# A change to a kernel

A Trainium2 kernel in raw Bass. Each change is traced through the code before it is run; then its result is given, and at the end why.

## The inputs

From the reference program:

~~~python
D_MODEL = 2048
BATCH = 1
SEQ = 256
DEPTH = 2
DEC_BATCH = 8
DEC_SEQ = 1
PAST_LEN = 1024
PAGE_SIZE = 128
CONV_CH = 1024
CONV_WIDTH = 31
CONV_STATE = CONV_WIDTH - 1
MLA_HEADS = 8
QK_NOPE = 128
QK_ROPE = 64
V_DIM = 128
MLA_WIDTH = MLA_HEADS * V_DIM
Q_LORA = 512
KV_LORA = 256
MLA_SCALE = (QK_NOPE + QK_ROPE) ** -0.5
ROPE_BASE = 10000.0
Q_BLOCK = 128
MIX_WIDTH = CONV_CH + MLA_WIDTH
IN_SPLITS = (CONV_CH, CONV_CH, CONV_CH, Q_LORA, KV_LORA, QK_ROPE, MLA_WIDTH)
IN_COLS = 3 * CONV_CH + Q_LORA + KV_LORA + QK_ROPE + MLA_WIDTH
N_MEM = 256
MEM_HEADS = 4
MEM_HEAD_DIM = 128
MEM_WIDTH = MEM_HEADS * MEM_HEAD_DIM
MEM_SCALE = MEM_HEAD_DIM ** -0.5
EPS = 1e-6
kernel_name = "hymba_conformer_mla_memxattn_step"
~~~

The reference program's inputs, by name, type and shape:

~~~text
x_prompt: float32 [1, 256, 2048]
x_sample: float32 [8, 1, 2048]
mem_prompt: float32 [1, 256, 2048]
cache_kv_latent: float32 [80, 2, 128, 256]
cache_k_rope: float32 [80, 2, 128, 64]
state_conv: float32 [8, 2, 30, 1024]
cache_mem_k: float32 [8, 2, 256, 4, 128]
cache_mem_v: float32 [8, 2, 256, 4, 128]
page_table: int32 [8, 8]
norm_mix_pre: float32 [2, 2048]
w_in: float32 [2, 2048, 4928]
conv_w: float32 [2, 31, 1024]
conv_b: float32 [2, 1024]
conv_ln_g: float32 [2, 1024]
conv_ln_b: float32 [2, 1024]
q_norm_g: float32 [2, 512]
w_uq: float32 [2, 512, 8, 192]
kv_norm_g: float32 [2, 256]
w_uk: float32 [2, 256, 8, 128]
w_uv: float32 [2, 256, 8, 128]
w_out: float32 [2, 2048, 2048]
norm_mix_post: float32 [2, 2048]
norm_x_pre: float32 [2, 2048]
norm_mem: float32 [2, 2048]
w_xq: float32 [2, 2048, 4, 128]
w_mk: float32 [2, 2048, 4, 128]
w_mv: float32 [2, 2048, 4, 128]
w_xo: float32 [2, 4, 128, 2048]
norm_x_post: float32 [2, 2048]
~~~

## The kernel

This version passes the check below. Parts that the changes do not touch are left out, as marked.

~~~python
import numpy as np
import concourse.bass as bass
from concourse import mybir
F32 = mybir.dt.float32
F32R = mybir.dt.float32r
I32 = mybir.dt.int32
ALU = mybir.AluOpType
ACT = mybir.ActivationFunctionType
AX = mybir.AxisListType.X
ds = bass.ds
P = 128
D = 2048
KC = D // P
TP = 256
NB = 8
T = TP + NB
# ... lines 17 to 31 left out
COL_KV = COL_Q + QL
COL_KPE = COL_KV + KVL
COL_GM = COL_KPE + DR
G_MIX, G_POST, G_XPRE, G_MEM, G_XPOST, C_B, LN_G, LN_B, G_Q, G_KV = 0, 16, 32, 48, 64, 80, 88, 96, 104, 108
NPAR = 110
NU = 72
NG = 84
U_KPE, U_HEAD, U_MK, U_OUT, U_MV, U_XQ, U_XO = 6, 8, 40, 44, 60, 64, 68
NST = 2
CHAIN_LAYER = 339
class Count:
    def __init__(self, nc, name, n, first=0):
        self.sem, self.n, self.first = nc.alloc_semaphore(name), n, first
    def at(self, l, k):
        return l * self.n + (k + self.first)
class Chain:
    def __init__(self, nc, eng, name, n):
        self.eng, self.sem, self.n, self.k, self.l = eng, nc.alloc_semaphore(name), n, 0, 0
    def step(self, ins):
        ins.then_inc(self.sem, 1)
        self.k += 1
        return self.k
    def wait(self, k=None):
        self.eng.wait_ge(self.sem, self.l * self.n + (self.k if k is None else k))
NP = NB // 2
PR = 32 + NB
QUADS, NCH = NB // 4, 8
PP = 2
KEYS = PP * PAGE
def build(nc, A, O):
    def sb(name, shape, dt=F32):
        return nc.alloc_sbuf_tensor(name, shape, dt)
    xT = sb("xT", [P, KC, T])
    whi = sb("whi", [P, 2, D], F32R)
    wlo = sb("wlo", [P, 2, D], F32R)
    stage = sb("stage", [P, NST, D])
    ident = sb("ident", [P, P])
    ones = sb("ones", [P, P])
    fold = sb("fold", [P, P])
    epsv = sb("epsv", [P, 1])
    cosT = sb("cosT", [P, T])
    sinT = sb("sinT", [P, T])
    cmask = sb("cmask", [P, 384])
    dmask = sb("dmask", [P, QUADS * NB])
    ptab = sb("ptab", [1, NB * NPAGE], I32)
    parall = sb("parall", [P, L, NPAR])
    lnh = sb("lnh", [P, 16])
    cwall = sb("cwall", [P, L, CC * CW])
    stdS = sb("stdS", [P, T])
    rs = sb("rs", [P, T])
    sqs = sb("sqs", [P, T])
    rowq = sb("rowq", [P, 8])
    rowr = sb("rowr", [P, 8])
    kvT = sb("kvT", [P, 2, T])
    kpeT = sb("kpeT", [P, T])
    cnew = sb("cnew", [NB, KVL])
    kpn = sb("kpn", [NB, DR])
    QLt = sb("QLt", [P, 2, NB, H])
    QPt = sb("QPt", [P, NB, H])
    OL = sb("OL", [P, 2, H, NB])
    SGD = sb("SGD", [P, H, NB])
    UT = sb("UT", [P, CC, CS + NB])
    uext = sb("uext", [P, CS + T])
    sm = sb("sm", [P, 16])
    smD = sb("smD", [P, 2, 8])
    ABYTES = KC * T * 4
    BASE = (nc.sbuf_base + 31) // 32 * 32
    def at(name, shape, off, dt=F32):
        n = int(np.prod(shape[1:])) * 4
        assert BASE + off + n <= nc.sbuf_usable_end, (name, BASE + off + n - nc.sbuf_usable_end)
        return nc.alloc_sbuf_tensor_at(name, shape, dt, offset=BASE + off)
    A0, A1, B0, B1, W = 0, ABYTES, 2 * ABYTES, 3 * ABYTES, 4 * ABYTES
    M = W + 42016
    HALF = ABYTES // 2
    Ahi = at("Ahi", [P, KC, T], A0, F32R)
    Alo = at("Alo", [P, KC, T], A1, F32R)
    Bhi = at("Bhi", [P, KC, T], B0, F32R)
    Blo = at("Blo", [P, KC, T], B1, F32R)
    xN = at("xN", [P, 2, D], B0)
    xsN = at("xsN", [NB, D], B1)
# ... lines 112 to 118 stand in the diff
    ysN = at("ysN", [NB, D], A0 + 16384)
    convY = at("convY", [P, CC, T], B0)
    sgc = at("sgc", [P, CC, T], B1)
    sqq = at("sqq", [P, 6, T], B0 + HALF)
    kvO = at("kvO", [P, 2, KVL], B0 + HALF + 6 * T * 4)
    ctxN = at("ctxN", [120, 2, CONV_CH], B1 + HALF)
    convctx = at("convctx", [P, CC, NB, CS], W)
    wuqN = at("wuqN", [P, 4, 2, DN], W + 7680)
    wuqR = at("wuqR", [P, 4, 2 * DR], W + 11776)
    wuk = at("wuk", [P, 2, 2, DN], W + 13824)
    qT = at("qT", [P, 4, T], W + 15872)
    a2 = at("a2", [P, T], W + 20096)
    tb = at("tb", [P, T], W + 21152)
    acc = [at(f"acc{e}", [P, TP], W + 22208 + 1024 * e) for e in range(2)]
    tg = at("tg", [P, T], W + 25376)
    g2 = at("g2", [P, T], W + 26432)
    sg = at("sg", [P, T], W + 27488)
    mf = at("mf", [P, TP], W + 40992)
    qnS = at("qnS", [P, T], W + 28672)
    qpr = at("qpr", [P, T], W + 29728)
    qsw = at("qsw", [P, T], W + 30784)
    kvS = at("kvS", [P, 512], W + 31840)
    sS = at("sS", [P, 384], W + 33888)
    pTS = at("pTS", [P, 384], W + 35424)
    wukT = [at(f"wukT{g}", [P, 256], o) for g, o in enumerate((W + 36960, W + 24256, B1 + 15 * T * 4, B0 + 15 * T * 4))]
    qlS = at("qlS", [96 + NB, KVL], W + 36960)
    qn8 = at("qn8", [P, 4, NB], W + 28544)
    kpO = at("kpO", [P, 2, DR], W + 29184)
    wuv = at("wuv", [P, 2, 2, DV], W + 38496)
    CPO = ((W, W + 4096), (W + 10240, W + 14336), (M, M + 8704))
    KRO = (W + 8192, W + 18432, M + 4096)
    cp = [[at(f"cp{e}_{pp}", [P, 4, KVL], CPO[e][pp]) for pp in range(PP)] for e in range(3)]
    kr = [at(f"kr{e}", [P, PP, 4, DR], KRO[e]) for e in range(3)]
    KT = at("KT", [P, 2, 4, KEYS], W + 30336)
    KTr = at("KTr", [P, 2, KEYS], W + 38528)
    sD = at("sD", [P, KEYS + NB], W + 40960)
    dred = at("dred", [P, CC, NB], W + 40576)
    wuvD = [at(f"wuvD{c}", [P, H * DV], CPO[2][c]) for c in range(2)]
    mfd = at("mfd", [P, H, NB], W + 34496)
    uT = at("uT", [CS + NB, CONV_CH], W + 20480)
    lnS = [at(f"lnS{c}", [P, T], W + 20480 + 1056 * c) for c in range(CC)]
    lnq = [at(f"lnq{e}", [P, 4, T], W + (24704, 20480)[e]) for e in range(2)]
    mkT = at("mkT", [P, MH, NM], M + 12800)
    pD = at("pD", [P, KEYS + P], M + 6144)
    oR = at("oR", [P, KVL], M + 7680)
    yg = at("yg", [P, KC, T], W)
    HFX = [at(f"HFX{e}", [P, CC, T], (B0, B1)[e]) for e in range(2)]
    rsx = at("rsx", [P, T], W + 24320)
    sqt = at("sqt", [P, 4, T], W + 21120)
    ssq = at("ssq", [P, T], W + 25344)
    mvN = at("mvN", [P, 2, MH, MD], W + 29440)
    mvT = at("mvT", [P, 2, NM], W + 33536)
    mkN = at("mkN", [P, 2, 2, MD], W + 35584)
    qX = at("qX", [P, MH, T], W + 16896)
    R = 96 + NB
    KTO = (W + 21120, W + 25216, M + 4096, M + 8192, A0, A0 + 4096, A0 + 8192, A0 + 12288)
    Kt = [at(f"Kt{b}", [P, 2, MH * MD], KTO[b]) for b in range(NB)]
    KTs = [at(f"KTs{e}", [P, MH, NM], A0 + 16384 + 4096 * e) for e in range(2)]
    sX = [at(f"sX{e}", [P, 2, NM], A0 + 24576 + 2048 * e) for e in range(2)]
    pX = [at(f"pX{e}", [P, 2, TP], A0 + 28672 + 2048 * e) for e in range(2)]
    Vt = [at(f"Vt{b}", [P, 2, MH * MD], (B0, B1)[b // 3] + MH * T * 4 + 4096 * (b % 3)) for b in range(6)]
    Vt += [at("Vt6", [P, 2, MH * MD], M), Kt[4]]
    qm = at("qm", [P, MH, NB, NB], W)
    pm = at("pm", [P, 2, MH, NB, NB], W + 4352)
    dX = at("dX", [R, NM], W + 8192)
    doX = at("doX", [R, MD], W + 9216)
    XOhi = at("XOhi", [P, MH, T], B0, F32R)
    XOlo = at("XOlo", [P, MH, T], B1, F32R)
    def bank(name):
        return nc.alloc_psum_tensor(name, [P, 512], F32)
    U = [bank("U0"), bank("U1")]
    ST = bank("ST")
    HAB = nc.alloc_psum_tensor("HAB", [P, 1024], F32)
    HA, HB = HAB[:, 0:512], HAB[:, 512:1024]
    HC, HD, HE = (bank(n) for n in ("HC", "HD", "HE"))
    allbanks = [U[0], U[1], ST, HA, HB, HC, HD, HE]
    def S(name):
        return nc.alloc_semaphore(name)
    credited = []
    def C(name, n, first=1, natural=False):
# ... lines 199 to 213 left out
    mem_sq, mem_scl, taps_mm, taps_ev = S("mem_sq"), S("mem_scl"), S("taps_mm"), S("taps_ev")
# ... lines 215 to 234 left out
    pT_mm, pT_ev, att_mm, mf_rdy, mhi, mlo = (C(n, H) for n in ("pT_mm", "pT_ev", "att_mm", "mf_rdy", "mhi", "mlo"))
# ... lines 236 to 410 left out
    def _(pool):
# ... lines 412 to 418 left out
        for l in range(L):
# ... lines 420 to 445 left out
            for i in range(3):
                if i < 2:
                    wait_apart(pool, unit_done.sem, unit_done.at(l, U_HEAD + 2 + 2 * i))
                    pool.dma_start(memN[i][:, :], A["mem_prompt"].rearrange("a (t p) d -> p (a t) d", p=P)[:, i, :]
# ... lines 450 to 502 left out
    def _(pe):
# ... lines 504 to 549 left out
        for l in range(L):
# ... lines 551 to 796 left out
            def memory_columns(r):
# ... lines 798 to 801 left out
                for c in range(2):
                    k = 2 * r + c
                    for t in range(2):
                        o = c * NM + t * P
                        last = tr(U[r % 2][:, o:o + P], memN[t][:, k * P:(k + 1) * P], ident[:, :])
# ... lines 807 to 1120 left out
    def _(act):
        A_ = nc.scalar.activation
        def copy(out, in_, scale=1.0):
            return A_(out, in_, ACT.Copy, scale=scale)
# ... lines 1125 to 1138 left out
        def row_squares(t):
# ... lines 1140 to 1147 left out
            A_(junk[0:r, :], src, ACT.Square, accum_out=rowq[0:r, t:t + 1]).then_inc(row_sq, 1)
        def root(stat_k, l, n, scale):
            act.wait_ge(stat.sem, stat_k)
            act.wait_ge(rsq.sem, n)
            A_(stdS[:, :], ST[:, 0:T], ACT.Sqrt, scale=scale, bias=epsv[:, 0:1]).then_inc(std.sem, 1)
        def scaled_root(l, r, scale):
            act.wait_ge(sv_rdy.sem, sv_rdy.at(l, r))
            A_(stdS[:, :], stdS[:, :], ACT.Sqrt, scale=scale, bias=epsv[:, 0:1]).then_inc(std.sem, 1)
# ... lines 1156 to 1159 left out
        for l in range(L):
            def hi(u, par2, part=None, half=None, ll=l, first=None):
# ... lines 1162 to 1165 left out
                if half is not None:
                    w = slice(half * D // 2, (half + 1) * D // 2)
# ... lines 1168 to 1209 left out
            else:
                for q in range(4):
                    act.wait_ge(x_upd.sem, x_upd.at(l, q - 3))
                    raw_upper(0, q, Ahi, G_MIX, par)
                    A_(yg[:, 4 * q:4 * q + 4, :], xT[:, 4 * q:4 * q + 4, :], ACT.Square).then_inc(sq_rdy.sem, 1)
                    if q == 1:
                        hi(1, 1)
            for j in range(6):
# ... lines 1218 to 1226 left out
                A_(sqq[:, j, :], U[j % 2][:, 0:T], ACT.Square).then_inc(u_evac.sem, 2 if j == 5 else 1)
                if l == 0 and j == 0:
                    row_squares(2)
                    act.wait_ge(row_sq, 3)
                    A_(rowq[:, 4:7], rowq[:, 0:3], ACT.Sqrt, scale=1.0 / D, bias=epsv[:, 0:1]).then_inc(row_sq, 1)
                if l == 0 and j == 1:
                    act.wait_ge(stat.sem, stat.at(0, 1))
                    copy(rsx[:, :], ST[:, 0:T]).then_inc(std.sem, 1)
                if l and j == 0:
                    partial(l, 1)
                    root(stat.at(l, 1), l, rsq.at(l, 0), 1.0 / (32 * D))
                if j == 2:
                    scaled_root(l, 1, 1.0 / KVL)
                if j == 4:
                    act.wait_ge(kvt_mm.sem, kvt_mm.at(l, 1))
                    copy(kvO[:, :, :].rearrange("p t r -> p (t r)"), HE[:, :]).then_inc(kvt_ev.sem, 1)
            step(6, 6)
            normed_upper(0)
            hi(8, 8)
            partial(l, 2)
            normed_upper(1)
            step(7, 7)
            copy(tg[:, :], HE[:, 0:T]).then_inc(u_evac.sem, 1)
            normed_upper(2)
            normed_upper(3)
            hi(9, 9)
            act.wait_ge(kvt_mm.sem, kvt_mm.at(l, 2))
            copy(qpr[:, :], HE[:, 0:T])
            for r in range(4):
                ins = copy(qsw[32 * (r ^ 1):32 * (r ^ 1) + 32, :], HE[32 * r:32 * r + 32, 0:T])
            ins.then_inc(kvt_ev.sem, 1)
            def up_copies(h):
                act.wait_ge(wkT_mm.sem, wkT_mm.at(l, h + 1))
                if h % 4 == 0:
                    act.wait_ge(ql_mm.sem, ql_mm.at(l, h // 2))
                elif h == 3:
                    act.wait_ge(st_lat, l * 64 + 16)
                copy(wukT[h % 4][:, :], HD[:, 0:256]).then_inc(wkT_ev.sem, 1)
                if h % 2 == 0:
                    act.wait_ge(qp_mm.sem, qp_mm.at(l, h // 2 + 1))
                    copy(qpr[:, :], HB[:, 0:T])
                    for r in range(4):
                        ins = copy(qsw[32 * (r ^ 1):32 * (r ^ 1) + 32, :], HB[32 * r:32 * r + 32, 0:T])
                    ins.then_inc(qp_ev.sem, 1)
                act.wait_ge(qn_mm.sem, qn_mm.at(l, h + 1))
                copy(qn8[:, h % 4, :], HA[:, TP:T])
                copy(qnS[:, :], HA[:, 0:T]).then_inc(qn_ev.sem, 1)
                act.wait_ge(kv_mm.sem, kv_mm.at(l, h + 1))
                copy(kvS[:, :], HC[:, :]).then_inc(kv_ev.sem, 1)
            def glu_halves(u, h, n):
                if n == 0:
                    act.wait_ge(glu.sem, glu.at(l, h))
                    copy(a2[:, :], U[0][:, 0:T], 0.5).then_inc(u_evac.sem, 1)
                else:
                    A_(tb[:, :], U[1][:, 0:T], ACT.Tanh, scale=0.5).then_inc(u_evac.sem, 1)
            def gate_halves(h, n):
                if n == 0:
                    act.wait_ge(sgm_done.sem, sgm_done.at(l, h))
                else:
                    act.wait_ge(sgc_done.sem, sgc_done.at(l, h + 1))
                A_(tg[:, :], U[n][:, 0:T], ACT.Tanh, scale=0.5)
                copy(g2[:, :], U[n][:, 0:T], 0.5).then_inc(u_evac.sem, 1)
            def head_exps(h):
                act.wait_ge(m_rdy.sem, m_rdy.at(l, 2 * h + 1))
                A_(sS[:, 0:P], sS[:, 0:P], ACT.Exp, scale=SCALE, bias=sm[:, 2:3], accum_out=sm[:, 4:5])
                A_(sS[:, P:384], sS[:, P:384], ACT.Exp, scale=SCALE, bias=sm[:, 3:4], accum_out=sm[:, 5:6]
                   ).then_inc(ex_rdy.sem, 1)
            def head_norms(h):
                act.wait_ge(m_rdy.sem, m_rdy.at(l, 2 * h + 2))
                copy(sS[:, 0:P], sS[:, 0:P], sm[:, 6:7])
                copy(sS[:, P:384], sS[:, P:384], sm[:, 7:8]).then_inc(p_rdy.sem, 1)
            def turn_copies(h):
                act.wait_ge(pT_mm.sem, pT_mm.at(l, h + 1))
                copy(pTS[:, :], HE[:, 0:384]).then_inc(pT_ev.sem, 1)
            def head_upper(h):
                act.wait_ge(mf_rdy.sem, mf_rdy.at(l, h + 1))
                act.wait_ge(st_lat, l * 64 + 16)
                copy(Bhi[:, h + CC, 0:TP], mf[:, :]).then_inc(mhi.sem, 1)
            step(U_HEAD, 0)
            hi(U_HEAD + 2, 0)
            glu_halves(U_HEAD, 0, 0)
            scaled_root(l, 2, 1.0 / (32 * QL))
            for q in range(4):
                act.wait_ge(ctx_mm.sem, ctx_mm.at(l, q + 1))
# ... lines 1311 to 1325 stand in the diff
            hi(U_HEAD + 3, 1)
            glu_halves(U_HEAD + 1, 0, 1)
            for h in range(H - 1):
                u = U_HEAD + 2 + 4 * h
                step(u, 0)
                hi(u + 2, 0)
                glu_halves(u, h + 1, 0)
                up_copies(h)
                if l == 0:
                    memory_squares(h)
                step(u + 1, 1)
                hi(u + 3, 1)
                glu_halves(u + 1, h + 1, 1)
                head_exps(h)
                head_norms(h)
                step(u + 2, 2)
                hi(u + 4, 0)
                gate_halves(h, 0)
                turn_copies(h)
                step(u + 3, 3)
                hi(u + 5, 1)
                gate_halves(h, 1)
                head_upper(h)
            def kt_evac(n, k):
                if k == 0:
                    act.wait_ge(ds_mm.sem, ds_mm.at(l, n))
                act.wait_ge(kt_mm.sem, kt_mm.at(l, 5 * n + k + 1))
                bk = kt_bank(n, k)
                if k < 4:
                    ins = copy(KT[:, k // 2, :, (k % 2) * P:(k % 2 + 1) * P], bk[:, :].rearrange("p (j n) -> p j n", n=P))
                else:
                    ins = copy(KTr[:, :, :], bk[:, :].rearrange("p (a n) -> p a n", n=KEYS))
                ins.then_inc(kt_act.sem, 1)
            def d_exp(n):
                e, g = n % 2, n % 4
                act.wait_ge(dm_rdy.sem, dm_rdy.at(l, n + 1))
                act.wait_ge(dpT_mm.sem, dpT_mm.at(l, n))
                ins = A_(sD[:, 0:KEYS], HC[:, 0:KEYS], ACT.Exp, scale=SCALE, bias=smD[:, e, 2:3], accum_out=smD[:, e, 3:4])
                if g == 0:
                    ins = A_(sD[:, KEYS:KEYS + NB], sD[:, KEYS:KEYS + NB], ACT.Exp, scale=SCALE, bias=smD[:, e, 2:3],
                             accum_out=smD[:, e, 4:5])
                ins.then_inc(dex.sem, 1)
            def d_alpha(n):
                if n % 4:
                    e = n % 2
                    A_(smD[:, e, 5:6], smD[:, 1 - e, 6:7], ACT.Exp, scale=SCALE, bias=smD[:, e, 2:3])
            def mem_upper(r):
                act.wait_ge(mn_mm.sem, mn_mm.at(l, r + 1))
                for c in range(2):
                    k = 2 * r + c
                    A_(Ahi[:, k, 0:NM], U[r % 2][:, c * NM:(c + 1) * NM], ACT.Copy,
                       scale=par[:, G_MEM + k:G_MEM + k + 1]).then_inc(mn_hi.sem, 1)
            def ln_scale(c):
                A_(lnS[c][:, :], convY[:, c, :], ACT.Tanh, scale=lnh[:, c:c + 1], bias=lnh[:, 8 + c:9 + c])
                A_(convY[:, c, :], convY[:, c, :], ACT.Identity, scale=lnh[:, c:c + 1], bias=lnh[:, 8 + c:9 + c]
                   ).then_inc(ln_act.sem, 1)
            def ln_upper(c):
                act.wait_ge(ln_f.sem, ln_f.at(l, c + 1))
                copy(Bhi[:, c, :], lnS[c][:, :]).then_inc(ln_hi.sem, 1)
            def mk_unit(s):
                step(U_MK + s, s)
                copy(mkT[:, s, :], U[s % 2][:, 0:NM]).then_inc(u_evac.sem, 1)
            def new_columns(q):
                act.wait_ge(ut_mm.sem, ut_mm.at(l, q + 1))
                copy(uT[:, 512 * q:512 * (q + 1)], (ST, HB)[q][0:CS + NB, :]).then_inc(ut_ev.sem, 1)
            def squares(half):
                if half == 0:
                    act.wait_ge(yc_rdy.sem, yc_rdy.at(l, 1))
                else:
                    act.wait_ge(st_conv, l * 32 + 32)
                A_(lnq[half][:, :, :], convY[:, 4 * half:4 * half + 4, :], ACT.Square).then_inc(ycsq.sem, 1)
            up_copies(H - 1)
            step(U_MK - 2, 0)
            hi(U_MK, 0)
            gate_halves(H - 1, 0)
            head_exps(H - 1)
            act.wait_ge(conv_done.sem, conv_done.at(l, H))
            new_columns(0)
            new_columns(1)
            head_norms(H - 1)
# ... lines 1406 to 1499 left out
            def root_table(n):
                act.wait_ge(std.sem, std.at(l, n))
                A_(sm[:, 12:13], epsv[:, 0:1], ACT.Sqrt)
# ... lines 1503 to 1505 left out
            def block_out(half, m, gain):
# ... lines 1507 to 1509 left out
                if m == 15:
                    A_(sqt[:, 3, :], bk, ACT.Square).then_inc(sq_last.sem, 1)
                    copy(yg[:, m, :], bk, par[:, gain + m:gain + m + 1]).then_inc(u_evac.sem, 1)
                else:
                    copy(yg[:, m, :], bk, par[:, gain + m:gain + m + 1])
                    A_(sqt[:, m % 4, :], bk, ACT.Square).then_inc(u_evac.sem, 1)
# ... lines 1516 to 1530 left out
            root(stat.at(l, 6), l, rsq.at(l, 4), 1.0 / D)
            for s in range(4):
# ... lines 1533 to 1542 left out
                A_(yg[:, 4 * s:4 * s + 4, :], xT[:, 4 * s:4 * s + 4, :], ACT.Square).then_inc(sq_rdy.sem, 1)
# ... lines 1544 to 1547 left out
            def x_probs(h):
# ... lines 1549 to 1551 left out
                for t in range(2):
                    ins = A_(sX[h % 2][:, t, :], (HA, HB)[h % 2][:, t * NM:(t + 1) * NM], ACT.Exp, scale=MSCALE,
                             bias=sm[:, 2 + t:3 + t], accum_out=sm[:, 4 + t:5 + t])
# ... lines 1555 to 1563 left out
            for h in range(MH):
# ... lines 1565 to 1569 left out
                if h == 0:
                    root(stat.at(l, 7), l, rsq.at(l, 5), 1.0 / (32 * D))
# ... lines 1572 to 1598 left out
            A_(dX[:, :], ST[0:R, 0:NM], ACT.Exp, scale=MSCALE, bias=sm[0:R, 8:9], accum_out=sm[0:R, 9:10]
# ... lines 1600 to 1622 left out
            if l < L - 1:
                root(stat.at(l, 8), l, rsq.at(l, 6), 1.0 / D)
        act.wait_ge(stat.sem, stat.at(L - 1, 8))
        act.wait_ge(rsq.sem, rsq.at(L - 1, 6))
        A_(stdS[:, 0:2 + NB], ST[:, 0:2 + NB], ACT.Sqrt, scale=1.0 / D, bias=epsv[:, 0:1]).then_inc(std.sem, 1)
# ... lines 1628 to 1631 left out
    def _(dve):
# ... lines 1633 to 1636 left out
        V.memset(rowq[:, :], 1.0)
# ... lines 1638 to 1646 left out
        for l in range(L):
# ... lines 1648 to 1710 left out
            for j in range(6):
# ... lines 1712 to 1714 left out
                if l == 0 and j == 0:
                    dve.wait_ge(row_sq, 4)
                    V.reciprocal(rowr[:, 0:3], rowq[:, 4:7]).then_inc(row_r, 1)
# ... lines 1718 to 1763 left out
            def memory_rows(t):
                if l == 0 and t == 0:
                    dve.wait_ge(mem_sq, 3)
                    V.reciprocal(rowr[:, 0:2], rowq[:, 4:6]).then_inc(row_r, 1)
                    dve.wait_ge(row_r, 2)
                dve.wait_ge(mem_row, 32 * l + 32)
                ins = V.tensor_scalar(memN[t][:, :], memN[t][:, :], rowr[:, t:t + 1], None, ALU.mult)
# ... lines 1771 to 2089 left out
            V.tensor_tensor(wlo[:, 0, 0:D // 2], stage[:, 0, 0:D // 2], whi[:, 0, 0:D // 2].bitcast(F32), ALU.subtract
                            ).then_inc(mfd_lo.sem, 1)
            dve.wait_ge(split_hi.sem, split_hi.at(l, U_OUT + 3))
            V.tensor_tensor(wlo[:, 0, D // 2:D], stage[:, 0, D // 2:D], whi[:, 0, D // 2:D].bitcast(F32), ALU.subtract
# ... lines 2094 to 2234 left out
_OUTS = [("yp", (1, TP, D)), ("ys", (NB, 1, D)), ("latp", (1, L, TP, KVL)), ("kpep", (1, L, TP, DR)),
# ... lines 2236 to 2268 left out
~~~

## The check

Each version is built for the chip and then run in the instruction-level simulator with its race detector on. The run must end, and the outputs must be finite and agree with the reference within bounds. A version can fail by a data race, a semaphore race, a deadlock, NaN or inf, wrong values, a read of memory that it has not written, or a refusal by the build. The simulator fills memory that was never written with NaN and refuses most reads of bytes that still belong to an earlier tile.

## Change 1, to the kernel above

~~~diff
--- before.py
+++ after.py
@@ -112,7 +112,7 @@
     memN = [at(f"memN{t}", [P, D], M + 4 * D * t) for t in range(2)]
     diag = at("diag", [P, T], W + 40960)
     junk = nc.alloc_sbuf_tensor_at("junk", [P, D], mybir.dt.bfloat16, offset=BASE + W)
-    junkM = nc.alloc_sbuf_tensor_at("junkM", [P, D], mybir.dt.bfloat16, offset=BASE + B0 + HALF + 2 * T * 4)
+    junkM = nc.alloc_sbuf_tensor_at("junkM", [P, D], mybir.dt.bfloat16, offset=BASE + B0 + HALF + 3 * T * 4)
     prow = at("prow", [NPAR, L, P], B1 + 8192)
     cwN = [at(f"cwN{e}", [CW, CONV_CH], W + (20096, 33888)[e]) for e in range(L)]
     yR = [at(f"yR{t}", [P, D], (M, A0 + 4096)[t]) for t in range(2)]
@@ -1311,15 +1311,15 @@
                 copy(convctx[:, 2 * q:2 * q + 2, :, :].rearrange("p c b s -> p (c b s)"),
                      (HA, HB, HC, HD)[q][:, 0:480]).then_inc(ctx_ev.sem, 1)
             def memory_squares(h):
-                if h == 1:
+                if h == 2:
                     act.wait_ge(row_sq, 4)
                     act.wait_ge(stat.sem, stat.at(0, 3))
                     act.wait_ge(mem_row, 32)
-                if h == 2:
+                if h == 3:
                     act.wait_ge(mem_sq, 1)
-                if h in (1, 2):
-                    A_(junkM[:, :], memN[h - 1][:, :], ACT.Square, accum_out=rowq[:, h - 1:h]).then_inc(mem_sq, 1)
-                if h == 3:
+                if h in (2, 3):
+                    A_(junkM[:, :], memN[h - 2][:, :], ACT.Square, accum_out=rowq[:, h - 2:h - 1]).then_inc(mem_sq, 1)
+                if h == 4:
                     act.wait_ge(mem_sq, 2)
                     A_(rowq[:, 4:6], rowq[:, 0:2], ACT.Sqrt, scale=1.0 / D, bias=epsv[:, 0:1]).then_inc(mem_sq, 1)
             step(U_HEAD + 1, 1)
~~~

### Trace

1. The hunks.
   - `junkM` moves from `B0 + HALF + 2 * T * 4` to `B0 + HALF + 3 * T * 4`.
   - `memory_squares` moves one head later. Its waits on `row_sq`, `stat`, `mem_row` go from h=1 to h=2, and `mem_sq, 1` goes from h=2 to h=3.
   - The squares of `memN[0]`, `memN[1]` run at h=2, 3 and still fill `rowq` columns 0 and 1.
   - The root into `rowq[:, 4:6]` moves from h=3 to h=4.

2. Bytes. T=264, so a row is 1056 bytes, ABYTES=16896 and HALF=8448. `junkM` is 2048 bf16, or 4096 bytes. It was at B0+10560..14656 and is now at B0+11616..15712. It is SBUF, evenly aligned and inside the B0 arena, which ends at 16896.

3. Neighbours there are as follows.
   - `convY` ends at B0+8448 and is clear.
   - `sqq` rows 0..5 cover 8448..14784. The new range overlaps rows 3..5.
   - `kvO` covers 14784..16832. The old range stopped short of it; the new one overlaps 928 bytes.
   - `wukT[3]` starts at 15840 and is clear by 128 bytes.
   - `Bhi[:, h + CC, :]` for head h is at 8448+1056h. The new range covers heads 3 to 6.

4. Is `sqq` still being read? The first square comes after `act.wait_ge(stat.sem, stat.at(0, 3))`, the same wait as before the change, and rows 3..5 were overlapped before as well. The producer of that count is left out, but no new `sqq` row is exposed.

5. Is the junk written over finished head rows? ACT's order at h=2 is `up_copies(2)`, square 0, then `head_upper(2)`, which writes row 10 at 10560..11616, just below the new start. At h=3 square 1 comes before `head_upper(3)`, which writes row 11 at 11616. So square 1 cannot clobber row 10 or lower, and with the old offset it would have hit row 10. The offset and the head shift agree. `head_upper(3)` follows square 1 on ACT, whose queue is strict FIFO. Before it, ACT also waits for `m_rdy` and `mf_rdy`. At h=4 `act.wait_ge(mem_sq, 2)` waits for completion.

6. Can the store of `kvO` still be reading when the junk lands at 14784..15712? That is the new overlap. `kvO` is written by ACT at j=4, and a DMA outside the printed lines stores it. At h=0 `head_upper(0)` does `act.wait_ge(st_lat, l * 64 + 16)`, and at h=1 again. Both stand on ACT's queue before `memory_squares(2)`. The same threshold is what releases `head_upper(6)`, whose row 14 is 14784..15808, exactly the first half of `kvO`, and `wukT[3]`, which covers its second half. Those writers show that a count of 16 is the release used for this buffer. The store line itself is left out. For layer 0 the threshold is 16, met before h=2. The ACT write of `kvO` is separated too: its store must have waited for `kvt_ev`.

7. Does every branch still run? H is 8, so `for h in range(H - 1)` gives h=0..6, and `memory_squares` is called for l=0 at each. h=2 brings `mem_sq` to 1, h=3 to 2, h=4 to 3. Columns: h=2 gives 0:1, h=3 gives 1:2, as `rowr[:, 0:2]` from `rowq[:, 4:6]` needs. `rowq` columns 4:6 were last read by the reciprocal of `rowr[:, 0:3]` after `row_sq` 4, a reader far earlier. The order of that reader against the later root is only loosened by more time.

8. Is `memN` present and intact? `mem_row` 32 covers two loads of 16, gated by `unit_done` counts 10 and 12, both of which ACT's steps have passed by the end of h=0. Waiting for them at h=2 closes no cycle. The overwriting of `memN[t]` is done by DVE's `memory_rows`, which waits for `mem_sq` 3, so a later square cannot read scaled rows.

9. Does DVE reach `dve.wait_ge(mem_sq, 3)` too early? ACT now supplies 3 at h=4, after `up_copies(4)` and after `head_upper(3)`, which needs `mf_rdy` for head 3. If DVE called `memory_rows(0)` before finishing head 3, ACT and DVE would wait on each other. The calls of `memory_rows` are left out. If they stand at head 4 or later, or after the heads, the wait is met: ACT's step at h=4 comes before `head_exps(4)`, and needs from DVE only work around splits and the earlier head. The printed lines show no cycle.

10. Further readers: `memory_columns` on PE turns `memN`, and `mem_upper` on ACT comes after the head loop, so ACT's h=4 lies well before. Layer 1 makes no squares; `rowr` persists.

11. Weighing. The riskiest new access is `junkM` over `kvO`, closed by `act.wait_ge(st_lat, l * 64 + 16)` in `head_upper(0)`. Against head rows, offset and head number match. The open risk is a hang at the unseen DVE call; no printed line shows it. The forecast is a pass.

Verdict before the run: it passes the check (chance of passing: 73 in 100).

### Result

The version passed the check. It also gave the right result on a Trainium2 chip.

## Why change 1 passed

A near version failed with a data race:

~~~text
RaceCondition: Single-core race (core 0)
WRITE(junkM_59) without proper synchronization with prior op READ(Bhi_51) which is DVE instruction #254, but this WRITE is only synchronized with DVE instructions through #253.
Prior Instruction I-15553 : DVE TensorTensor wait:S[mhi]>=4 out=[dt.float32r@Blo_52_set+2640:[[4224, 128], [1, 256]]] in=[dt.float32@mf_83_set:[[256, 128], [1, 256]], dt.float32@Bhi_51_set+2640:[[4224, 128], [1, 256]]] op=AluOpType.subtract  update:S[mlo]++1
[cut]
~~~

From that version to this one:

~~~diff
--- before.py
+++ after.py
@@ -113,5 +113,5 @@
     diag = at("diag", [P, T], W + 40960)
     junk = nc.alloc_sbuf_tensor_at("junk", [P, D], mybir.dt.bfloat16, offset=BASE + W)
-    junkM = nc.alloc_sbuf_tensor_at("junkM", [P, D], mybir.dt.bfloat16, offset=BASE + B0 + HALF + 2 * T * 4)
+    junkM = nc.alloc_sbuf_tensor_at("junkM", [P, D], mybir.dt.bfloat16, offset=BASE + B0 + HALF + 3 * T * 4)
     prow = at("prow", [NPAR, L, P], B1 + 8192)
     cwN = [at(f"cwN{e}", [CW, CONV_CH], W + (20096, 33888)[e]) for e in range(L)]
~~~

`junkM` holds 4096 bytes. A `Bhi` row is T * 4 = 1056 bytes, and head h owns row h + 8. `memory_squares(3)` now runs after `head_upper(2)`, so rows 8 to 10 may already hold finished heads. With `3 * T * 4` the scratch starts at B0+11616, which is row 11. ACT writes that row in `head_upper(3)`, behind the square on the same queue.

With `2 * T * 4` the scratch starts at B0+10560, or element 2640, which is row 10. The message shows that element: DVE reads `Bhi_51_set+2640` in the subtract that makes `Blo` for head 2, and ACT's `junkM_59` write is ordered only through DVE #253, while the read is #254. The write is the second square, at h=3: the read is of head 2's row, which `head_upper(2)` writes, and the first square precedes `head_upper(2)` on ACT's queue. The lines between the two versions change only the offset.

Before the change, both squares preceded `head_upper(2)`, which protected row 10 under the old offset. The deciding rule comes from the code and the message: the scratch must start above every head row already written. Waiting for DVE alone would still leave junk in row 10's upper half (not run).

The trace in hindsight. The forecast was right. Step 5 decided it: it placed square 1 after `head_upper(2)` and said that "with the old offset it would have hit row 10", which is the row the near version's message names.
Step 6 says of `wukT[3]` that it "covers its second half". That half is 15808..16832, while `wukT[3]` is 15840..16864, so 32 bytes stay uncovered.
Step 11 ranks `kvO` as the riskiest new access. The near version does not test that: its scratch ends at B0+14656, below `kvO`, and its fault is at row 10, which step 5 had covered.
Steps 4, 6, 7, 8 and 9 rested on left-out lines: the `stat` count, the `kvO` store, whatever orders the later root after the printed reciprocal that reads `rowq[:, 4:7]` (more time alone orders nothing), the `memN` load increments and the `memory_rows` calls. The pass settles these for the simulator; the chip run gave the right result.

To carry over. When scratch laid over an output buffer is used one loop trip later, list which rows are finished by then and check that the scratch starts above them, by byte range and by the order (queue order and waits) of its write against each row's writer and readers.
